# A change to a kernel

A Trainium2 kernel in raw Bass. Each change is traced through the code before it is run; then its result is given, and at the end why.

## The inputs

From the reference program:

~~~python
D_MODEL = 1024
BATCH = 1
SEQ = 512
DEPTH = 2
HEAD_DIM = 64
ROT_DIM = HEAD_DIM // 4
ROPE_THETA = 500000.0
NORM_EPS = 1e-6
Q_BLOCK = 128
D_FF = 2816
SB_HEADS = 4
NSA_HEADS = 8
NSA_GROUPS = 2
NSA_HPG = NSA_HEADS // NSA_GROUPS
NSA_CMP_LEN = 32
NSA_CMP_STRIDE = 16
NSA_CMP_HIDDEN = 2 * HEAD_DIM
NSA_SEL_LEN = 64
NSA_SEL_N = 16
NSA_WINDOW = 512
NSA_FORCED_SCORE = 1.0e4
DSA_HEADS = 4
DSA_IDX_HEADS = 8
DSA_IDX_DIM = 32
DSA_IDX_ROT = DSA_IDX_DIM // 4
DSA_TOPK = 256
SB_W = SB_HEADS * HEAD_DIM
NSA_QW = NSA_HEADS * HEAD_DIM
NSA_KVW = NSA_GROUPS * HEAD_DIM
DSA_QW = DSA_HEADS * HEAD_DIM
IN_WIDTHS = (SB_W, SB_W, SB_W,
             NSA_QW, NSA_KVW, NSA_KVW, NSA_KVW, NSA_KVW, NSA_KVW, NSA_KVW, 3 * NSA_HEADS,
             DSA_QW, HEAD_DIM, HEAD_DIM, DSA_IDX_HEADS * DSA_IDX_DIM, DSA_IDX_DIM, DSA_IDX_HEADS)
D_IN = sum(IN_WIDTHS)
DEPTH_2 = 1
HEADS_PER_GROUP = 8
DILATED_GROUPS = ((128, 1), (512, 4), (2048, 16))
N_GROUPS = len(DILATED_GROUPS)
def setup_inputs(seed=0):
    out = dict(first_inputs(seed))
    for name, value in second_inputs(seed + 1).items():
        if name != "x":
            out[name + "_2"] = value
    return out
def setup_inputs(seed=0):
    import zlib
    import numpy as np
    out = dict(_drawn_inputs(seed))
    spreads = {}
    factors = {'ffn1_norm': 2.922,
     'nsa_q_norm': 8.0,
     'nsa_k_norm': 8.0,
     'dsa_q_norm': 8.0,
     'dsa_k_norm': 8.0,
     'ffn2_norm': 4.012,
     'b_glu_2': 24.033,
     'b_conv_ln_2': 24.805,
     'rel_bias_table_2': 8.0,
     'g_pre_mix_2': 8.0,
     'b_dw_2': 31.689,
     'g_conv_ln_2': 8.0,
     'b_conv_out_2': 37.349,
     'g_post_mix_2': 8.0,
     'g_pre_ffn_2': 7.27,
     'g_post_ffn_2': 8.0}
    for name, (base, spread) in spreads.items():
        noise = np.random.default_rng([zlib.crc32(name.encode()), seed]).standard_normal(out[name].shape)
        drawn = base * np.exp(spread * noise) if base else spread * noise
        out[name] = jnp.asarray(drawn.astype(out[name].dtype))
    for name, factor in factors.items():
        out[name] = (out[name] * factor).astype(out[name].dtype)
    return out
~~~

## The kernel

This version passes the check below. Parts that the changes do not touch are left out, as marked.

~~~python
import math
import itertools
from contextlib import ExitStack
import numpy as np
import concourse.bass as bass
from concourse import mybir
P = 128
F32 = mybir.dt.float32
F32R = mybir.dt.float32r
ALU = mybir.AluOpType
ACT = mybir.ActivationFunctionType
AX = mybir.AxisListType
D, S, L = 1024, 512, 2
KD = D // P
# ... lines 15 to 20 left out
UNIT = 8 * P
SLOTS = 4
AHEAD = 3
GATE_UNITS, GATE_SLOTS = 16, 2
FFN_UNITS = 2 * FT + KD * 3
HD, G, SB_H = 64, 2, 4
STRIDE, NC = 16, 32
IDX_D = 32
# ... lines 29 to 31 left out
NG, NH2, CW = 3, 8, 31
CU = S + CW - 1
BW = 640
B2_WIDTHS = dict(b_value=KD, b_gate=KD, b_dw=KD, w_dw=KD * CW, g_ln=KD, b_ln=KD, b_conv_out=KD, g_post_mix=KD, g_post_ffn=KD)
B2 = {n: (sum(list(B2_WIDTHS.values())[:i]), w) for i, (n, w) in enumerate(B2_WIDTHS.items())}
B2_COLS = sum(B2_WIDTHS.values())
SBUF_END = 229344
class Place:
    def __init__(self, nc, start):
        self.nc, self.at, self.most = nc, start, start
    def tensor(self, name, cols, dtype=F32):
        t = self.nc.alloc_sbuf_tensor_at(name, [P, cols], dtype, offset=self.at)
        self.at += -(-cols * 4 // 32) * 32
        assert self.at <= 229368, (name, self.at)
        return t
def program(nc, A, out, layers=L, dumps=()):
    n_units = A["units"].shape[0]
    fixed = Place(nc, 16512)
# ... lines 50 to 52 left out
    h_hi = fixed.tensor("h_hi", KD * S, F32R)
    h_lo = fixed.tensor("h_lo", KD * S, F32R)
    raw = [fixed.tensor(f"unit_raw{s}", UNIT) for s in range(SLOTS)]
    w_hi, w_lo = [], []
    for i in range(SLOTS):
        if i == GATE_SLOTS:
            w_idle_at = fixed.at
        w_hi.append(fixed.tensor(f"unit_hi{i}", UNIT, F32R))
        w_lo.append(fixed.tensor(f"unit_lo{i}", UNIT, F32R))
    cst = fixed.tensor("constants", A["constants"].shape[1])
    gains = fixed.tensor("gains", A["gains"].shape[1])
# ... lines 64 to 69 stand in the diff
    ident, ones = cst[:, 0:P], cst[:, P:2 * P]
    inv_d_sq = cst[:, 2 * P:3 * P]
    inv_d = inv_d_sq[:, 0:1]
    arena = fixed.at
# ... lines 74 to 83 left out
    o_lo = part3.tensor("o_lo", KD * S, F32R)
    m_hi = part3.tensor("m_hi", KD * S, F32R)
    m_lo = part3.tensor("m_lo", KD * S, F32R)
# ... lines 87 to 119 left out
    cmp_t, gate_z = idle.tensor("cmp_t", 256), idle.tensor("gate_z", S)
# ... lines 121 to 146 left out
    b2 = nc.alloc_sbuf_tensor_at("block2_columns", [P, B2_COLS], F32, offset=SBUF_END - B2_COLS * 4)
# ... lines 148 to 152 left out
    u_conv = blk.tensor("u_conv", KD * CU)
    merge = Place(nc, blk.at)
    m_lo2 = merge.tensor("m_lo2", KD * S, F32R)
    ya = nc.alloc_sbuf_tensor_at("ya", [P, KD * S], F32, offset=merge.at)
    m_hi2 = merge.tensor("m_hi2", KD * S, F32R)
    c_hi_at = merge.at
# ... lines 159 to 165 stand in the diff
    o_hi2 = split_o.tensor("o_hi2", 4 * S, F32R)
    v2 = blk.tensor("v2", TB * NG * 512)
    qk = [blk.tensor(f"qk{i}", 6 * S) for i in range(2)]
# ... lines 169 to 173 left out
    y_mix = nc.alloc_sbuf_tensor_at("y_mix", [P, KD * S], F32, offset=c_hi_at)
    x_kept = nc.dram_tensor("x_kept", (P, KD * S), F32, kind="Internal").ap()
    gates_kept = nc.dram_tensor("gates_kept", (GATE_UNITS, P, S), F32, kind="Internal").ap()
    bias_once = nc.dram_tensor("bias_once", (NG * NH2, BW), F32, kind="Internal").ap()
    bias_dram = nc.dram_tensor("bias_rows", (NG * NH2, P * BW), F32, kind="Internal").ap()
    def bc(name, i):
        return b2[:, B2[name][0] + i:B2[name][0] + i + 1]
    def tile(t, k, n=S):
        return t[:, k * n:(k + 1) * n]
    bank = [nc.alloc_psum_tensor(f"bank{i}", [P, S], F32) for i in range(8)]
# ... lines 184 to 188 left out
    unit_hi, unit_lo, unit_used = sem("unit_hi_done"), sem("unit_lo_done"), sem("unit_used")
    arrived, released = sem("arrived"), sem("released")
    passed = sem("passed")
    gate_sent = sem("gate_sent")
    stored, x_final, x_final_pool = sem("stored"), sem("x_final"), sem("x_final_pool")
# ... lines 194 to 200 stand in the diff
              "cmp_exp cmp_sub merged_o o_hi o_lo o_tr sig branches part_sum m_val m_hi m_lo "
              "silu prod act_hi act_lo x_new sq zeroed ssq_add").split():
        s[n] = sem(n)
# ... lines 204 to 206 left out
    def fence(e, f):
        e.drain().then_inc(arrived, 1)
        if e is nc.gpsimd:
            e.wait_ge(arrived, 4 * f + 4)
            e.sem_inc(passed, 1)
# ... lines 212 to 214 left out
        e.sem_inc(passed, 1)
    def split_hi(act, r, u):
        act.wait_ge(raw_full[u % SLOTS], 16 * (r + u // SLOTS + 1))
        if not isinstance(r, int) or r * SLOTS + u >= SLOTS:
            act.wait_ge(unit_used, SLOTS * r + u - (SLOTS - 1) + 1)
        nc.scalar.activation(w_hi[u % SLOTS][:], raw[u % SLOTS][:], ACT.Copy).then_inc(unit_hi, 1)
    def split_lo(dve, r, u):
        dve.wait_ge(unit_hi, SLOTS * r + u + 1)
        nc.vector.tensor_tensor(w_lo[u % SLOTS][:], raw[u % SLOTS][:], w_hi[u % SLOTS][:].bitcast(F32),
                                ALU.subtract).then_inc(unit_lo, 1)
    def three(out_ap, w_h, w_l, r_h, r_l, first, last):
        nc.tensor.matmul(out_ap, w_h, r_h, start=first, stop=False)
        nc.tensor.matmul(out_ap, w_h, r_l, start=False, stop=False)
        return nc.tensor.matmul(out_ap, w_l, r_h, start=False, stop=last)
    def unit_product(pe, r, u, dst, hi, lo, k0=0, n=8, first=True, last=True, late=None, each=None):
        pe.wait_ge(unit_lo, SLOTS * r + u + 1)
        for k in range(n):
            w = slice(k * P, (k + 1) * P)
            if late is not None and k == n - 1:
                pe.wait_ge(late, n)
            if each is not None:
                pe.wait_ge(each, k + 1)
            mm = three(dst, w_hi[u % SLOTS][:, w], w_lo[u % SLOTS][:, w], tile(hi, k0 + k), tile(lo, k0 + k),
                       first and k == 0, last and k == n - 1)
        mm.then_inc(unit_used, 1)
    SPREAD_AT = 5
    def unit_part(pe, r, u, dst, first, end):
        if first == 0:
            pe.wait_ge(unit_lo, SLOTS * r + u + 1)
        for k in range(first, end):
            w = slice(k * P, (k + 1) * P)
            mm = three(dst[:], w_hi[u % SLOTS][:, w], w_lo[u % SLOTS][:, w], tile(h_hi, k), tile(h_lo, k), k == 0, k == KD - 1)
        if end == KD:
            mm.then_inc(unit_used, 1)
# ... lines 249 to 255 left out
    def sum_pe(pe):
        pe.wait_ge(consts_loaded, 16)
        for b in range(TB):
            mm = nc.tensor.matmul(bank[7][:, b:b + 1], ssq[:, b * P:(b + 1) * P], inv_d, start=True, stop=True)
        mm.then_inc(s["stat_sum"], 1)
# ... lines 261 to 275 left out
    def stats_dve(dve, use):
        dve.wait_ge(s["stat_std"], use + 1)
        nc.vector.reciprocal(tiny[:, 4:4 + TB], tiny[:, 0:TB]).then_inc(s["stat_rs"], 1)
        dve.wait_ge(s["stat_rs"], use + 1)
        for b in range(TB):
            nc.vector.tensor_scalar(diag[:, b * P:(b + 1) * P], ident, tiny[:, 4 + b:5 + b], None,
                                    ALU.mult).then_inc(s["stat_diag"], 1)
        dve.wait_ge(s["rstd"], use + 1)
    def scaled_hi(act, xk, hk, gain):
        nc.scalar.activation(hk, xk, ACT.Copy, scale=gain).then_inc(s["h_hi"], 1)
# ... lines 286 to 289 left out
    def ffn_pe(pe, f, r, post=False):
# ... lines 291 to 336 left out
    def ffn_act(act, f, r, g=None, last=False):
# ... lines 338 to 363 left out
    def ffn_dve(dve, f, r, g=None, last=False):
# ... lines 365 to 369 left out
        dve.sem_inc(s["x_new"], 2)
# ... lines 371 to 420 left out
            nc.gpsimd.tensor_tensor(ssq[:], ssq[:], sq[m % 2][:], ALU.add).then_inc(s["ssq_add"], 1)
# ... lines 422 to 424 left out
    def natural_unit(pe, r, u, banks, k0, nk, cols, first, last, read=None):
# ... lines 426 to 603 left out
    def mix1_dve(dve, f, r):
# ... lines 605 to 643 left out
        for u in range(32):
# ... lines 645 to 667 left out
            for c in range(3):
                for pair, at in enumerate((14, 15)):
# ... lines 670 to 675 left out
                    for b in blocks:
                        last = normalise(4 * c + b, zn[b], every, n, gn[:, c * 512:c * 512 + n * HD],
                                         cos16[:, b * 16:(b + 1) * 16], sin16[:, b * 16:(b + 1) * 16])
                        if c == 2:
                            link(last)
                            last = rope(zn[b][:, 128:512], every, 12, IDX_D, 4, cos8[:, b * 8:(b + 1) * 8], sin8[:, b * 8:(b + 1) * 8])
# ... lines 682 to 732 left out
        b, at = divmod(q, JOBS)
        uses = [("turn", *tile_of(q))] if tile_of(q) else []
# ... lines 735 to 757 left out
    gate_pieces, gate_end, at = {}, {0: -1}, 24 + GATE_FIRST
# ... lines 759 to 790 left out
    def mix2_pe(pe, f, r):
# ... lines 792 to 807 left out
        def turn(n, kb):
            pe.wait_ge(s["job_exp"], 4 * n + 4)
            dst = ring(("turn", n, kb))
            for c in range(4):
                mm = nc.tensor.transpose(dst[:, c * P:(c + 1) * P], prob[n % 2][:, c * S + kb * P:c * S + (kb + 1) * P], ident)
            mm.then_inc(s["ring_in"], 1)
# ... lines 814 to 840 left out
        def index(b, h):
            n, rows = (b + 1) * P, slice(32 * (h % 4), 32 * (h % 4) + 32)
            nc.tensor.matmul(ring(("index", b, h))[:, 0:n], heads_t[rows, (9 + h // 4) * S + b * P:(9 + h // 4) * S + (b + 1) * P],
                             heads_t[rows, 11 * S:11 * S + n], start=True, stop=True).then_inc(s["ring_in"], 1)
# ... lines 845 to 955 left out
            nc.scalar.activation(qk_hi_tile(t), tile(heads_t, t), ACT.Copy).then_inc(s["split_hi"], 1)
# ... lines 957 to 971 left out
                src = arrives(("turn", *tile_of(q)))
# ... lines 973 to 1099 left out
                dve.sem_inc(s["o_out"], 1)
# ... lines 1101 to 1122 left out
            nc.vector.tensor_tensor(tile(qk_lo, t), tile(heads_t, t), qk_hi_tile(t).bitcast(F32), ALU.subtract).then_inc(s["split_lo"], 1)
        dve.wait_ge(s["split_hi"], 10)
        nc.vector.tensor_tensor(kc_lo[:], kc_t[:], kc_hi[:].bitcast(F32), ALU.subtract).then_inc(s["split_lo"], 1)
# ... lines 1126 to 1181 left out
    def mix3_act(act, f, r, gn_col, l):
        def gates_in(m):
            if m == 0:
                act.wait_ge(gate_sent, 16 * GATE_UNITS * l + 16 * GATE_UNITS)
            act.dma_start(sig_ab[m % 2][:].rearrange("p (e t) -> p e t", e=2),
                          gates_kept[2 * m:2 * m + 2].rearrange("e p t -> p e t")).then_inc(s[f"sig_in{m % 2}"], 16)
# ... lines 1188 to 1208 left out
            nc.scalar.activation(tile(m_hi, m), val[0][:], ACT.Copy).then_inc(s["m_hi"], 1)
# ... lines 1210 to 1229 left out
        dve.sem_inc(s["x_new"], 2)
# ... lines 1231 to 1233 left out
            nc.vector.tensor_tensor(tile(o_lo, t), tile(o_t, t), tile(o_hi, t).bitcast(F32), ALU.subtract).then_inc(s["o_lo"], 1)
# ... lines 1235 to 1250 left out
            nc.vector.tensor_tensor(sig_c[m % 3][:], sig_c[m % 3][:], branch_bank(m, 2)[:], ALU.mult).then_inc(s["branches"], 1)
# ... lines 1252 to 1254 left out
            nc.vector.tensor_tensor(val[0][:], part[0][:], sig_c[m % 3][:], ALU.add).then_inc(s["m_val"], 1)
            dve.wait_ge(s["m_hi"], m + 1)
            nc.vector.tensor_tensor(tile(m_lo, m), val[0][:], tile(m_hi, m).bitcast(F32), ALU.subtract).then_inc(s["m_lo"], 1)
# ... lines 1258 to 1266 left out
                nc.vector.tensor_tensor(x[:, a], x[:, a], bank[3 + t % 2][:], ALU.add).then_inc(s["x_new"], 1)
# ... lines 1268 to 1272 left out
    def bias_rows_pe(pe):
        pe.wait_ge(s["bias_tab_in"], 32)
        for g in range(NG):
# ... lines 1276 to 1278 left out
            nc.tensor.matmul(bank[2 * g + 1][0:NH2, 0:P], lhs, hot[:, 512:BW], start=True, stop=True).then_inc(s["bias_mm"], 1)
    def bias_loads_act(act):
        act.dma_start(bias_tab[0:33, :], A["bias_table"]).then_inc(s["bias_tab_in"], 16)
        act.dma_start(one_hot[0:33, :], A["bias_one_hot"]).then_inc(s["bias_tab_in"], 16)
    def bias_rows_act(act):
        for g in range(NG):
            act.wait_ge(s["bias_mm"], g + 1)
            row = bias_row[0:NH2, g * BW:(g + 1) * BW]
            nc.scalar.activation(row[:, 0:512], bank[2 * g][0:NH2, :], ACT.Copy)
            nc.scalar.activation(row[:, 512:BW], bank[2 * g + 1][0:NH2, 0:P], ACT.Copy).then_inc(s["bias_out_a"], 1)
    def bias_rows_pool(pool):
        for g in range(NG):
            pool.wait_ge(s["bias_out_a"], g + 1)
            pool.dma_start(bias_once[g * NH2:(g + 1) * NH2], bias_row[0:NH2, g * BW:(g + 1) * BW]).then_inc(bias_made, 16)
    def bias_copies_pool(pool, l):
        n = NG * NH2 // L
        pool.wait_ge(bias_made, 16 * NG)
        rows = bias_once[bass.ds(n * l, n)].unsqueeze(1).to_broadcast([n, P, BW])
# ... lines 1297 to 1302 stand in the diff
    def job2(n):
        return n // 8, n // 4, n % 4
    def qk_tile(p, h, i):
        return slice(64 * (h % 2), 64 * (h % 2) + 64), qk[p % 2], i * S
    def blk1_pe(pe, f, r):
        pe.wait_ge(s["h_lo"], 2)
# ... lines 1309 to 1368 left out
        def slot(p, t):
            if 0 <= t - 2 < 8:
                pv(8 * p + t - 2)
            if t < 8:
                sc(8 * p + t)
            if 0 <= t - 1 < 8:
                tr(8 * p + t - 1)
        for p in range(PAIRS):
            for i in range(6):
                u = 28 + 6 * p + i
                pe.wait_ge(s["v_out"], 3 * TB)
                if 6 * p + i >= 2:
                    pe.wait_ge(s["qk_out"], 6 * p + i - 1)
                pe.wait_ge(unit_lo, SLOTS * r + u + 1)
                for k in range(KD):
                    w = slice(k * P, (k + 1) * P)
                    mm = three(bank[i % 2][:], w_hi[u % SLOTS][:, w], w_lo[u % SLOTS][:, w], tile(h_hi, k), tile(h_lo, k),
                               k == 0, k == KD - 1)
                    if k == 3 and p > 0:
                        slot(p - 1, 2 * i)
# ... lines 1389 to 1396 stand in the diff
        stats_act(act, 0, eps_col[:, 0:1])
        for u in range(12):
            split_hi(act, r, u + AHEAD)
            if u >= 8:
                act.wait_ge(unit_used, SLOTS * r + u + 1 + 1)
                for k in (2 * u - 16, 2 * u - 15):
                    act.wait_ge(s["h_f32"], k + 1)
                    nc.scalar.activation(tile(h_hi, k), val[k % 2][:], ACT.Copy).then_inc(s["h_hi"], 1)
            if u % 4 == 3:
                g = u // 4
                act.wait_ge(s["stat_rs"], 1)
                act.wait_ge(unit_used, SLOTS * r + u + 1 + 1)
# ... lines 1409 to 1412 left out
        for u in range(12, 28):
            c, j = divmod(u - 12, 2)
            split_hi(act, r, u + AHEAD)
            if j == 1:
                act.wait_ge(unit_used, SLOTS * r + u + 1 + 1)
# ... lines 1418 to 1420 left out
        def slot(p, t):
            if not 1 <= t <= 8:
                return
            n = 8 * p + t - 1
            b = n % 4
            (c0, c1, c2), width = spans(b)
            act.wait_ge(s["job_red"], n + 1)
            if n >= 1:
                act.wait_ge(s["job_tr"], n)
            nc.scalar.activation(prob2[:, 0:width], neg_s2[:, 0:width], ACT.Exp, scale=-1.0, bias=neg_m2[:, n:n + 1],
                                 accum_out=den2[:, n:n + 1]).then_inc(s["job_exp"], 1)
            act.wait_ge(s["job_tr"], n + 1)
            if n >= 1:
                act.wait_ge(s["job_pv"], n)
            for g, (at, w) in enumerate((c0, c1, c2)):
                a = nc.scalar.activation(prob_t2[:, at:at + w], bank[5 + g][:, 0:w], ACT.Copy)
            a.then_inc(s["pt_out"], 1)
        for p in range(PAIRS):
            for i in range(6):
                u = 28 + 6 * p + i
                split_hi(act, r, u + AHEAD)
                if p > 0:
                    slot(p - 1, 2 * i)
                act.wait_ge(unit_used, SLOTS * r + u + 1 + 1)
                if p >= 2 and i == 0:
                    act.wait_ge(s["job_pv"], 8 * (p - 1))
                nc.scalar.activation(qk[p % 2][:, i * S:(i + 1) * S], bank[i % 2][:], ACT.Copy,
# ... lines 1448 to 1455 stand in the diff
        nc.vector.tensor_copy(ssq[:], bank[6][:]).then_inc(s["rs_out"], 1)
        dve.wait_ge(s["rs_out"], 1)
        def normalised(k):
            if k >= 2:
                dve.wait_ge(s["h_lo"], k - 1)
            g = 3 * L * KD + k
            nc.vector.scalar_tensor_tensor(out=val[k % 2][:], in0=tile(x, k), scalar=gains[:, g:g + 1], in1=ssq[:],
                                           op0=ALU.mult, op1=ALU.mult).then_inc(s["h_f32"], 1)
        def normalised_lo(k):
            dve.wait_ge(s["h_hi"], k + 1)
            nc.vector.tensor_tensor(tile(h_lo, k), val[k % 2][:], tile(h_hi, k).bitcast(F32), ALU.subtract).then_inc(s["h_lo"], 1)
        taps = [(c, k) for c in range(KD) for k in range(CW)]
        at = [0]
        def convolve(count, tiles):
            while count > 0 and at[0] < len(taps) and taps[at[0]][0] < tiles:
                c, k = taps[at[0]]
                u0 = c * CU
                w = bc("w_dw", c * CW + k)
                if at[0] > 0:
                    dve.wait_ge(s["conv"], at[0])
                if k == 0:
                    dve.wait_ge(s["glu"], c + 1)
                    ins = nc.vector.tensor_scalar(val[0][:], u_conv[:, u0:u0 + S], w, bc("b_dw", c), ALU.mult, ALU.add)
                else:
                    dst = val[0][:] if k < CW - 1 else u_conv[:, u0 + CW - 1:u0 + CU]
                    ins = nc.vector.scalar_tensor_tensor(out=dst, in0=u_conv[:, u0 + k:u0 + k + S], scalar=w, in1=val[0][:],
                                                         op0=ALU.mult, op1=ALU.add)
                ins.then_inc(s["conv"], 1)
                at[0] += 1
                count -= 1
# ... lines 1486 to 1504 left out
        def slot(p, t):
            if 0 <= t - 2 < 8:
                n = 8 * p + t - 2
                _, h, b = job2(n)
                dve.wait_ge(s["job_pv"], n + 1)
                nc.vector.reciprocal(rden2[:, n:n + 1], den2[:, n:n + 1]).then_inc(s["dve_step"], 1)
                dve.wait_ge(s["dve_step"], n + 1)
                nc.vector.tensor_scalar(o2[:, b * 512 + h * HD:b * 512 + (h + 1) * HD], o_bank, rden2[:, n:n + 1], None,
                                        ALU.mult).then_inc(s["o_out"], 1)
            if t < 8:
                n = 8 * p + t
                _, h, b = job2(n)
                dve.wait_ge(s["job_sc"], n + 1)
                dve.wait_ge(bias_in[h % 2], 16 * 3 * (h // 2 + 1))
                if n >= 1:
                    dve.wait_ge(s["job_exp"], n)
                for g, (c0, w) in enumerate(spans(b)[0]):
                    off = (256, 768, 1280)[g]
                    ins = nc.vector.tensor_tensor_reduce(out=neg_s2[:, c0:c0 + w], in0=bank[2 + g][:, 0:w],
                                                         in1=bias_t[h % 2][:, off - w:off], scale=-1.0, scalar=3e38,
                                                         op0=ALU.add, op1=ALU.min, accum_out=neg_m3[:, g:g + 1])
                ins.then_inc(s["job_parts"], 1)
                dve.wait_ge(s["job_parts"], n + 1)
                nc.vector.tensor_reduce(neg_m2[:, n:n + 1], neg_m3[:, 0:3], AX.X, ALU.min).then_inc(s["job_red"], 1)
                dve.wait_ge(s["job_red"], n + 1)
        for p in range(PAIRS):
            for i in range(6):
                u = 28 + 6 * p + i
                split_lo(dve, r, u + AHEAD)
                for half in range(2):
# ... lines 1535 to 1543 stand in the diff
        pool.wait_ge(bias_stored, 16 * L)
        for h in range(NH2):
            if h >= 2:
                pool.wait_ge(s["job_red"], 4 * (h - 1))
            for g in range(NG):
                src = bias_dram[g * NH2 + h][P - 1:P - 1 + P * (BW - 1)].rearrange("(a w) -> a w", w=BW - 1)
# ... lines 1550 to 1636 stand in the diff
            if m >= 2:
                act.wait_ge(s["sq_summed"], m - 1)
            nc.scalar.activation(sq[m % 2][:], tile(y_mix, m), ACT.Square).then_inc(s["sq"], 1)
        stats_act(act, 1, eps_col[:, 0:1], bank[5])
        for k in range(KD):
            act.wait_ge(s["x_post"], k + 1)
            g = (3 * L + 1) * KD + k
            scaled_hi(act, tile(x, k), tile(h_hi, k), gains[:, g:g + 1])
            if k >= 2:
                act.wait_ge(s["sq_summed"], KD - 1 + k - 1)
# ... lines 1647 to 1654 stand in the diff
            nc.vector.tensor_tensor(tile(o_lo2, t), bank[t % 2][:], tile(o_hi2, t).bitcast(F32), ALU.subtract).then_inc(s["o_lo"], 1)
        dve.wait_ge(s["mean"], 1)
# ... lines 1657 to 1665 stand in the diff
                    dve.wait_ge(s["c_lo"], k - 1)
                nc.vector.scalar_tensor_tensor(out=val[k % 2][:], in0=u_conv[:, k * CU + CW - 1:(k + 1) * CU],
                                               scalar=bc("g_ln", k), in1=bank[6][:], op0=ALU.mult, op1=ALU.mult).then_inc(s["c_norm"], 1)
            if k >= 1:
# ... lines 1670 to 1696 stand in the diff
                if k >= 2:
                    dve.wait_ge(s["x_post"], k - 1)
                nc.vector.scalar_tensor_tensor(out=val[k % 2][:], in0=tile(y_mix, k), scalar=bc("g_post_mix", k), in1=bank[6][:],
                                               op0=ALU.mult, op1=ALU.mult).then_inc(s["y_norm"], 1)
# ... lines 1701 to 1703 left out
    def blk2_pool(pool, f):
        fence(pool, f)
        nc.gpsimd.memset(ssq[:], 0.0).then_inc(s["ssq_add"], 2)
        sum_squares(pool)
        for k in range(KD):
            pool.wait_ge(s["y_norm"], k + 1)
            nc.gpsimd.tensor_tensor(tile(x, k), tile(x, k), val[k % 2][:], ALU.add).then_inc(s["x_post"], 1)
# ... lines 1711 to 1725 left out
    PER_LAYER, PHASES = 52, 5
    R2, F2 = L * PER_LAYER, L * PHASES
    with nc.Block() as block:
        @block.sync
        def _(sp):
# ... lines 1731 to 1738 left out
            with sp.Fori(1, n_units // SLOTS) as r:
                for q in range(SLOTS):
                    sp.wait_ge(unit_lo, SLOTS * r + q - (SLOTS - 1))
# ... lines 1742 to 1750 left out
        def _(pe):
            pe.sem_inc(unit_used, 1)
            bias_rows_pe(pe)
            with pe.Fori(0, L) as l:
                r, f = l * PER_LAYER, l * PHASES
                ffn_pe(pe, f, r)
                mix1_pe(pe, f + 1, r + 17)
                mix2_pe(pe, f + 2, r + 25)
# ... lines 1759 to 1766 stand in the diff
            bias_rows_act(act)
            act.wait_ge(gains_loaded, 16)
            for m in range(KD):
                act.wait_ge(loaded[m // 2], 16)
                scaled_hi(act, tile(x, m), tile(h_hi, m), gains[:, m:m + 1])
                if m >= 3:
                    act.wait_ge(s["ssq_add"], m - 2)
                nc.scalar.activation(sq[m % 2][:] if m else ssq[:], tile(x, m), ACT.Square).then_inc(s["sq"], 1)
# ... lines 1775 to 1778 left out
            with act.Fori(0, L) as l:
                r, f = l * PER_LAYER, l * PHASES
                ffn_act(act, f, r, 3 * KD * l + KD)
                mix1_act(act, f + 1, r + 17, l)
                mix2_act(act, f + 2, r + 25, l)
# ... lines 1784 to 1791 stand in the diff
            nc.vector.memset(eps_col[:, 1:2], LN_EPS)
            dve.wait_ge(gains_loaded, 16)
            for m in range(KD):
                dve.wait_ge(loaded[m // 2], 16)
                scaled_lo(dve, tile(x, m), tile(h_hi, m), tile(h_lo, m), gains[:, m:m + 1], m + 1)
                if m == 1:
                    split_lo(dve, 0, 0)
                if m >= 1:
                    dve.wait_ge(s["sq"], m + 1)
                    if m >= 2:
                        dve.wait_ge(s["ssq_add"], m - 1)
                    nc.vector.tensor_tensor(ssq[:], ssq[:], sq[m % 2][:], ALU.add).then_inc(s["ssq_add"], 1)
# ... lines 1804 to 1806 left out
            with dve.Fori(0, L) as l:
                r, f = l * PER_LAYER, l * PHASES
                ffn_dve(dve, f, r, 3 * KD * l + KD)
                mix1_dve(dve, f + 1, r + 17)
                mix2_dve(dve, f + 2, r + 25)
# ... lines 1812 to 1819 stand in the diff
            with pool.Fori(0, L) as l:
                f = l * PHASES
                ffn_pool(pool, f)
# ... lines 1823 to 1833 left out
def whole_units(w):
    return column_tiles(w).reshape(-1, P, UNIT)
def gate_up_units(w):
    return w.reshape(KD, P, 2, FT, P).transpose(3, 2, 1, 0, 4).reshape(2 * FT, P, UNIT)
def down_units(w):
    tiles = column_tiles(w)
# ... lines 1840 to 1843 left out
def natural_units(w):
    q = w.shape[1] // 512
    return w.reshape(4, 2, P, q, 512).transpose(3, 0, 2, 1, 4).reshape(4 * q, P, UNIT)
# ... lines 1847 to 1852 left out
def mixer_units(a, l):
    w, parts, at = a["w_in"][l], {}, 0
# ... lines 1855 to 1867 left out
    branches = whole_units(np.concatenate([a["w_br_a"][l], heads_b, a["w_br_c"][l]], 0))
    merge = [gates[2, :2]]
# ... lines 1870 to 1874 left out
def block2_units(a):
    w = a["w_in_2"][0]
    aw = NG * NH2 * HD
    q, k, v = w[:, :aw], w[:, aw:2 * aw], w[:, 2 * aw:3 * aw]
    glu, ga, gc = w[:, 3 * aw:3 * aw + 2 * D], w[:, 3 * aw + 2 * D:3 * aw + 3 * D], w[:, 3 * aw + 3 * D:]
    glu = whole_units(glu).reshape(2, KD, P, UNIT).transpose(1, 0, 2, 3).reshape(2 * KD, P, UNIT)
# ... lines 1881 to 1888 stand in the diff
    w2 = a["nsa_cmp_w2"][l].transpose(1, 0, 2).reshape(P, 2 * HD)
    pos = a["nsa_cmp_pe"][l].reshape(2, 2, STRIDE, HD).transpose(3, 0, 1, 2).reshape(HD, 4 * STRIDE)
    return np.concatenate([np.broadcast_to(row, (P, len(row))), w2, np.concatenate([pos, pos])], 1)
def rope_table(pos, rot):
    inv = (np.float32(500000.0) ** (-np.arange(0, rot, 2, dtype=np.float32) / np.float32(rot))).astype(np.float32)
# ... lines 1894 to 1953 left out
~~~

## The check

Each version is built for the chip and then run in the instruction-level simulator with its race detector on. The run must end, and the outputs must be finite and agree with the reference within bounds. A version can fail by a data race, a semaphore race, a deadlock, NaN or inf, wrong values, a read of memory that it has not written, or a refusal by the build. The simulator fills memory that was never written with NaN and refuses most reads of bytes that still belong to an earlier tile.

## Change 1, to the kernel above

~~~diff
--- before.py
+++ after.py
@@ -64,6 +64,7 @@
     tiny = fixed.tensor("norm_small", 8)
     eps_col = fixed.tensor("eps_col", 2)
     val = [fixed.tensor(f"val{i}", S) for i in range(2)]
+    sq_at = fixed.at
     sq = [fixed.tensor(f"sq{i}", S) for i in range(2)]
     ssq = fixed.tensor("ssq", S)
     diag = val[0]
@@ -159,7 +160,8 @@
     c_hi = merge.tensor("c_hi", KD * S, F32R)
     c_lo = merge.tensor("c_lo", KD * S, F32R)
     o_lo2 = nc.alloc_sbuf_tensor_at("o_lo2", [P, 4 * S], F32R, offset=merge.at)
-    sig2 = [merge.tensor(f"sig2_{i}", S) for i in range(2)]
+    sig2 = [merge.tensor(f"sig2_{i}", 2 * S) for i in range(3)]
+    sig2.append(nc.alloc_sbuf_tensor_at("sig2_3", [P, 2 * S], F32, offset=sq_at))
     part2_ = [merge.tensor(f"part2_{i}", S) for i in range(2)]
     o2 = blk.tensor("o2", TB * NH2 * HD)
     split_o = Place(nc, blk.at)
@@ -194,7 +196,7 @@
     bias_made, bias_stored = sem("bias_made"), sem("bias_stored")
     bias_in = [sem(f"bias_in{i}") for i in range(2)]
     s = {}
-    for n in ("gains_in bias_tab_in bias_mm bias_out_a bias_out_v glu qk_out o_out conv job_parts mean centred c_norm c_val c_hi c_lo ya_out x_post y_norm "
+    for n in ("gains_in bias_tab_in bias_mm bias_out_a bias_out_v glu qk_out o_out conv job_parts mean centred c_norm c_val c_hi c_lo ya_out x_post y_norm sig_kept "
               "sq_summed stat_sum stat_std stat_rs stat_diag rstd h_f32 h_hi h_lo "
               "dve_step x_val x_hi x_lo pad sb_out v_out t_out turned roped small_out hid cmp_mm cmp_keys cmp_turned mixer_in zn head_sum head_std gates vcb_zero x_sent x_back gate_z ab_scaled sig_in0 sig_in1 "
               "job_red job_sc job_exp job_tr job_pv pt_out ring_in ring_out o_part gate up sig_ab rs_out hid_n hid_tr split_hi split_lo coef cmp_scaled sb_z sb_sp sb_c sb_w sb_o sb_d sb_zm sb_abs sb_e sb_ln idx_acc "
@@ -1297,6 +1299,12 @@
         pool.dma_start(bias_dram[bass.ds(n * l, n)].rearrange("h (a w) -> h a w", w=BW), rows).then_inc(bias_stored, 16)
     PAIRS = NH2 // 2
     VB = ([0, 1, 2, 3], [4, 5, 6, 7], [0, 1, 2, 3])
+    GATES2, TAIL_FIRST = 8, 28 + 6 * PAIRS
+    BLK1_GROUPS, BLK2_GROUPS = 15, 7
+    TAIL_SLOTS = 10
+    SENT_BASE = 16 * GATE_UNITS * L
+    def tail_slots(e, k):
+        return [t for t in range(TAIL_SLOTS) if (2 * t + 1) * KD * GATES2 // (2 * TAIL_SLOTS) == KD * e + k]
     def spans(b):
         n0, n = min(b + 1, 2) * P, (b + 1) * P
         return ((0, n0), (n0, n), (n0 + n, n)), n0 + 2 * n
@@ -1389,8 +1397,21 @@
                 mm.then_inc(unit_used, 1)
                 if p > 0:
                     slot(p - 1, 2 * i + 1)
-        for t in range(10):
-            slot(PAIRS - 1, t)
+        for e in range(GATES2):
+            u = TAIL_FIRST + e
+            if e < 2:
+                pe.wait_ge(s["qk_out"], 6 * PAIRS - 1 + e)
+            else:
+                pe.wait_ge(s["gate_z"], e - 1)
+            pe.wait_ge(unit_lo, SLOTS * r + u + 1)
+            for k in range(KD):
+                w = slice(k * P, (k + 1) * P)
+                mm = three(bank[e % 2][:], w_hi[u % SLOTS][:, w], w_lo[u % SLOTS][:, w], tile(h_hi, k), tile(h_lo, k),
+                           k == 0, k == KD - 1)
+                if k == KD - 1:
+                    mm.then_inc(unit_used, 1)
+                for t in tail_slots(e, k):
+                    slot(PAIRS - 1, t)
     def blk1_act(act, f, r):
         fence(act, f)
         act.dma_start(b2[:], A["block2_columns"]).then_inc(s["mixer_in"], 16)
@@ -1448,8 +1469,17 @@
                                      scale=QS if i % 2 == 0 else 1.0).then_inc(s["qk_out"], 1)
                 if p > 0:
                     slot(p - 1, 2 * i + 1)
-        for t in range(10):
-            slot(PAIRS - 1, t)
+        act.wait_ge(s["glu"], KD)
+        for e in range(GATES2):
+            u = TAIL_FIRST + e
+            split_hi(act, r, u + AHEAD)
+            for k in range(KD):
+                for t in tail_slots(e, k):
+                    slot(PAIRS - 1, t)
+            act.wait_ge(unit_used, SLOTS * r + u + 1 + 1)
+            if e >= 2:
+                act.wait_ge(gate_sent, SENT_BASE + 16 * (e - 1))
+            nc.scalar.activation(sq[e % 2][:], bank[e % 2][:], ACT.Copy).then_inc(s["gate_z"], 1)
     def blk1_dve(dve, f, r):
         fence(dve, f)
         stats_dve(dve, 0)
@@ -1535,9 +1565,12 @@
                     if p > 0:
                         slot(p - 1, 2 * i + half)
                     convolve(3, KD)
-        for t in range(10):
-            slot(PAIRS - 1, t)
-            convolve(3, KD)
+        for e in range(GATES2):
+            split_lo(dve, r, TAIL_FIRST + e + AHEAD)
+            for k in range(KD):
+                for t in tail_slots(e, k):
+                    slot(PAIRS - 1, t)
+                    convolve(3, KD)
         convolve(1000, KD)
     def blk1_pool(pool, f):
         fence(pool, f)
@@ -1550,87 +1583,154 @@
                 lo = 256 if g == 0 else 0
                 off = (0, 256, 768)[g]
                 pool.dma_start(bias_t[h % 2][:, off:off + 512 - lo], src[:, lo:512]).then_inc(bias_in[h % 2], 16)
+        for e in range(GATES2):
+            pool.wait_ge(s["gate_z"], e + 1)
+            if e >= 1:
+                pool.wait_ge(gate_sent, SENT_BASE + 16 * e)
+            pool.dma_start(gates_kept[e], sq[e % 2][:]).then_inc(gate_sent, 16)
+    CONV_UNIT = (8, 9, 12, 15, 16, 17, 18, 19)
+    GATES_AT = {2: (10, 11), 3: (13, 14)}
+    GATE_BANKS = ((2, 3), (4, 0), (2, 3), (4, 0))
+    MIX_FIRST = 20
+    def conv_bank(m):
+        return bank[(1, 5)[m % 2]]
+    def sig_of(m):
+        return sig2[m % 2 if m not in (4, 5) else m - 2]
     def blk2_pe(pe, f, r):
+        unit_product(pe, r, 0, bank[2][:], h_hi, h_lo)
         fence(pe, f)
-        for k in range(KD):
-            mm = nc.tensor.matmul(bank[5][:], inv_d_sq, u_conv[:, k * CU + CW - 1:(k + 1) * CU], start=(k == 0), stop=(k == KD - 1))
-        mm.then_inc(s["mean"], 1)
-        for t in range(4):
+        def turn(t):
             if t >= 2:
                 pe.wait_ge(s["o_lo"], t - 1)
             for b in range(TB):
                 mm = nc.tensor.transpose(bank[t % 2][:, b * P:(b + 1) * P], o2[:, b * 512 + t * P:b * 512 + (t + 1) * P], ident)
             mm.then_inc(s["o_tr"], 1)
-        pe.wait_ge(s["o_lo"], 4)
-        for u in range(4):
+        def attention_out(u, no, banks, free):
             pe.wait_ge(unit_lo, SLOTS * r + u + 1)
             for i in range(2):
-                if 2 * u + i >= 2:
-                    pe.wait_ge(s["ya_out"], 2 * u + i - 1)
+                if free[i]:
+                    pe.wait_ge(s["ya_out"], free[i])
                 for k in range(4):
+                    if no == 0 and i == 0:
+                        pe.wait_ge(s["o_lo"], max(k, 1) + 1)
                     w = slice((4 * i + k) * P, (4 * i + k + 1) * P)
-                    mm = three(bank[i][:], w_hi[u][:, w], w_lo[u][:, w], tile(o_hi2, k), tile(o_lo2, k), k == 0, k == 3)
+                    mm = three(bank[banks[i]][:], w_hi[u % SLOTS][:, w], w_lo[u % SLOTS][:, w], tile(o_hi2, k), tile(o_lo2, k), k == 0, k == 3)
             mm.then_inc(unit_used, 1)
-            if u == 2:
-                pe.wait_ge(s["ssq_add"], 2 + KD)
-                sum_pe(pe)
+        turn(0)
+        turn(1)
+        for k in range(KD):
+            mm = nc.tensor.matmul(bank[5][:], inv_d_sq, u_conv[:, k * CU + CW - 1:(k + 1) * CU], start=(k == 0), stop=(k == KD - 1))
+        mm.then_inc(s["mean"], 1)
+        turn(2)
+        turn(3)
+        attention_out(1, 0, (3, 4), (0, 0))
+        attention_out(2, 1, (0, 1), (0, 0))
+        pe.wait_ge(s["ssq_add"], 2 + KD)
+        sum_pe(pe)
+        pe.wait_ge(s["ya_out"], 2)
+        unit_part(pe, r, 3, bank[3], 0, SPREAD_AT)
         spread_pe(pe, 0)
-        pe.wait_ge(s["ya_out"], KD)
-        with pe.Fori(0, 2) as i:
-            for t in range(4):
-                pe.wait_ge(s["m_val"], 4 * i + t + 1)
-                for j in range(3):
-                    hi, lo = (c_hi, c_lo) if j == 2 else (h_hi, h_lo)
-                    if j == 2:
-                        pe.wait_ge(s["c_lo"], KD)
-                    unit_product(pe, r + 1 + 3 * i, 3 * t + j, bank[3 * (t % 2) + j][:], hi, lo)
+        unit_part(pe, r, 3, bank[3], SPREAD_AT, KD)
+        attention_out(4, 2, (4, 0), (2, 3))
+        attention_out(5, 3, (1, 5), (4, 4))
+        pe.wait_ge(s["ya_out"], 5)
+        unit_product(pe, r, 6, bank[4][:], h_hi, h_lo)
+        pe.wait_ge(s["ya_out"], 6)
+        unit_product(pe, r, 7, bank[0][:], h_hi, h_lo)
+        for m in range(KD):
+            for j, u in enumerate(GATES_AT.get(m, ())):
+                pe.wait_ge(s["sig"], 2 * m - 4 + j + 1)
+                unit_product(pe, r, u, bank[GATE_BANKS[m][j]][:], h_hi, h_lo)
+            if m < 2:
+                pe.wait_ge(s["ya_out"], 7 + m)
+            else:
+                pe.wait_ge(s["branches"], m - 1)
+            unit_product(pe, r, CONV_UNIT[m], conv_bank(m)[:], c_hi, c_lo, each=s["c_lo"] if m == 0 else None)
         pe.wait_ge(s["m_lo"], KD - 1)
         for m in range(KD):
             pe.wait_ge(s["x_new"], m + 1)
-            unit_product(pe, r + 7 + m // 4, m % 4, bank[6 + m % 2][:], m_hi2, m_lo2, late=s["m_lo"])
+            unit_product(pe, r, MIX_FIRST + m, bank[6 + m % 2][:], m_hi2, m_lo2, late=s["m_lo"])
             if m >= 1:
                 tile_sum_pe(pe, m - 1, KD + m, bank[5], s["sq_summed"])
         tile_sum_pe(pe, KD - 1, 2 * KD, bank[5], s["stat_sum"])
         spread_pe(pe, 1)
     def blk2_act(act, f, r):
+        def gates_in(m):
+            act.dma_start(sig_of(m)[:].rearrange("p (e t) -> p e t", e=2),
+                          gates_kept[2 * m - 8:2 * m - 6].rearrange("e p t -> p e t")).then_inc(s[f"sig_in{m % 2}"], 16)
         fence(act, f)
         for t in range(4):
             act.wait_ge(s["o_tr"], t + 1)
             nc.scalar.activation(tile(o_hi2, t), bank[t % 2][:], ACT.Copy).then_inc(s["o_hi"], 1)
+        act.wait_ge(gate_sent, SENT_BASE + 16 * GATES2)
         def square(k):
             act.wait_ge(s["centred"], k + 1)
             act.wait_ge(s["ssq_add"], k + 1)
             nc.scalar.activation(sq[k % 2][:], u_conv[:, k * CU + CW - 1:(k + 1) * CU], ACT.Square).then_inc(s["sq"], 1)
-        def attention_out(u):
+        def attention_out(u, no, banks):
             act.wait_ge(unit_used, SLOTS * r + u + 1 + 1)
             for i in range(2):
-                nc.scalar.activation(tile(ya, 2 * u + i), bank[i][:], ACT.Copy).then_inc(s["ya_out"], 1)
-        split_hi(act, r, AHEAD)
-        for u, tiles in enumerate(((0, 1, 2), (3, 4, 5), (6, 7))):
-            for k in tiles:
-                square(k)
-            attention_out(u)
-            split_hi(act, r, u + 1 + AHEAD)
+                nc.scalar.activation(tile(ya, 2 * no + i), bank[banks[i]][:], ACT.Copy).then_inc(s["ya_out"], 1)
+        def sigmoids(m):
+            if m < 4:
+                act.wait_ge(unit_used, SLOTS * r + (GATES_AT[m][1] if m in GATES_AT else 7) + 1 + 1)
+                if m >= 2:
+                    act.wait_ge(s["branches"], m - 1)
+                for j in range(2):
+                    nc.scalar.activation(sig_of(m)[:, j * S:(j + 1) * S], bank[GATE_BANKS[m][j]][:], ACT.Sigmoid).then_inc(s["sig"], 1)
+            else:
+                act.wait_ge(s[f"sig_in{m % 2}"], 16 * (m // 2 - 1))
+                nc.scalar.activation(sig_of(m)[:], sig_of(m)[:], ACT.Sigmoid).then_inc(s["sig_kept"], 1)
+        split_hi(act, r, 3)
+        for k in range(KD):
+            square(k)
+            if k == 4:
+                attention_out(1, 0, (3, 4))
+                split_hi(act, r, 4)
+        gates_in(4)
+        attention_out(2, 1, (0, 1))
+        split_hi(act, r, 5)
         stats_act(act, 0, eps_col[:, 1:2])
+        gates_in(5)
+        split_hi(act, r, 6)
         for k in range(KD):
             act.wait_ge(s["c_norm"], k + 1)
             nc.scalar.activation(val[k % 2][:], val[k % 2][:], ACT.Silu, bias=bc("b_ln", k)).then_inc(s["c_val"], 1)
             act.wait_ge(s["c_val"], k + 1)
             nc.scalar.activation(tile(c_hi, k), val[k % 2][:], ACT.Copy).then_inc(s["c_hi"], 1)
-            if k == 0:
-                attention_out(3)
-        with act.Fori(0, 2) as i:
-            for t in range(4):
-                for j in range(3):
-                    split_hi(act, r + 1 + 3 * i, 3 * t + j + AHEAD)
-                    if j < 2:
-                        act.wait_ge(unit_used, SLOTS * (r + 1 + 3 * i) + 3 * t + j + 1 + 1)
-                        act.wait_ge(s["branches"], 4 * i + t + 1)
-                        nc.scalar.activation(sig2[j][:], bank[3 * (t % 2) + j][:], ACT.Sigmoid).then_inc(s["sig"], 1)
-                act.wait_ge(s["m_val"], 4 * i + t + 3)
-                nc.scalar.activation(m_hi2[:, bass.ds(4 * i * S + t * S, S)], val[t % 2][:], ACT.Copy).then_inc(s["m_hi"], 1)
+            if k == 1:
+                split_hi(act, r, 7)
+            if k == 4:
+                attention_out(4, 2, (4, 0))
+                split_hi(act, r, 8)
+            if k == 7:
+                attention_out(5, 3, (1, 5))
+                split_hi(act, r, 9)
+                split_hi(act, r, 10)
+        act.wait_ge(unit_used, SLOTS * r + 3 + 1 + 1)
+        sigmoids(0)
+        sigmoids(1)
+        for u in range(8, MIX_FIRST):
+            split_hi(act, r, u + AHEAD)
+            m = CONV_UNIT.index(u) if u in CONV_UNIT else None
+            if m in GATES_AT:
+                sigmoids(m)
+            if u == 10:
+                sigmoids(4)
+                sigmoids(5)
+            if u == 13:
+                gates_in(6)
+            if u == 14:
+                sigmoids(6)
+            if u == 16:
+                gates_in(7)
+            if u == 17:
+                sigmoids(7)
+            if m is not None:
+                act.wait_ge(s["m_val"], m + 1)
+                nc.scalar.activation(tile(m_hi2, m), val[m % 2][:], ACT.Copy).then_inc(s["m_hi"], 1)
         for m in range(KD):
-            split_hi(act, r + 7 + m // 4, m % 4 + AHEAD)
+            split_hi(act, r, MIX_FIRST + m + AHEAD)
             act.wait_ge(s["x_new"], m + 3)
             if m == 0:
                 act.wait_ge(s["ssq_add"], KD + 2)
@@ -1647,8 +1747,6 @@
             nc.scalar.activation(sq[k % 2][:], tile(x, k), ACT.Square).then_inc(s["sq"], 1)
     def blk2_dve(dve, f, r):
         fence(dve, f)
-        dve.sem_inc(s["m_val"], 2)
-        dve.sem_inc(s["branches"], 1)
         dve.sem_inc(s["x_new"], 2)
         for t in range(4):
             dve.wait_ge(s["o_hi"], t + 1)
@@ -1657,9 +1755,10 @@
         for k in range(KD):
             uk = u_conv[:, k * CU + CW - 1:(k + 1) * CU]
             nc.vector.tensor_tensor(uk, uk, bank[5][:], ALU.subtract).then_inc(s["centred"], 1)
-        for u in range(AHEAD):
-            split_lo(dve, r, u + AHEAD)
-        stats_dve(dve, 0)
+        for u in range(3, 7):
+            split_lo(dve, r, u)
+            if u == 5:
+                stats_dve(dve, 0)
         for k in range(KD + 1):
             if k < KD:
                 if k >= 2:
@@ -1670,27 +1769,31 @@
                 dve.wait_ge(s["c_hi"], k)
                 nc.vector.tensor_tensor(tile(c_lo, k - 1), val[(k - 1) % 2][:], tile(c_hi, k - 1).bitcast(F32),
                                         ALU.subtract).then_inc(s["c_lo"], 1)
-            if k == 0:
-                split_lo(dve, r, 2 * AHEAD)
-        with dve.Fori(0, 2) as i:
-            for t in range(4):
-                for j in range(3):
-                    split_lo(dve, r + 1 + 3 * i, 3 * t + j + AHEAD)
-                dve.wait_ge(unit_used, SLOTS * (r + 1 + 3 * i) + 3 * t + 3 + 1)
-                dve.wait_ge(s["sig"], 8 * i + 2 * t + 2)
-                a = bass.ds(4 * i * S + t * S, S)
-                nc.vector.tensor_tensor(part2_[0][:], sig2[0][:], ya[:, a], ALU.mult)
-                nc.vector.scalar_tensor_tensor(out=part2_[1][:], in0=bank[3 * (t % 2) + 2][:], scalar=b2[:, bass.ds(B2["b_conv_out"][0] + 4 * i + t, 1)],
-                                               in1=sig2[1][:], op0=ALU.add, op1=ALU.mult).then_inc(s["branches"], 1)
-                dve.wait_ge(s["branches"], 4 * i + t + 2)
-                nc.vector.tensor_tensor(val[t % 2][:], part2_[0][:], part2_[1][:], ALU.add).then_inc(s["m_val"], 1)
-                dve.wait_ge(s["m_hi"], 4 * i + t + 1)
-                nc.vector.tensor_tensor(m_lo2[:, a], val[t % 2][:], m_hi2[:, a].bitcast(F32), ALU.subtract).then_inc(s["m_lo"], 1)
-        with dve.Fori(0, 2) as i:
-            for t in range(4):
-                split_lo(dve, r + 7 + i, t + AHEAD)
-                dve.wait_ge(unit_used, SLOTS * (r + 7 + i) + t + 1 + 1)
-                nc.vector.tensor_copy(y_mix[:, bass.ds(4 * i * S + t * S, S)], bank[6 + t % 2][:]).then_inc(s["x_new"], 1)
+            if k in (3, 6):
+                split_lo(dve, r, 7 + k // 6)
+        split_lo(dve, r, 9)
+        split_lo(dve, r, 10)
+        for u in range(8, MIX_FIRST):
+            split_lo(dve, r, u + AHEAD)
+            if u not in CONV_UNIT:
+                continue
+            m = CONV_UNIT.index(u)
+            dve.wait_ge(unit_used, SLOTS * r + u + 1 + 1)
+            if m < 4:
+                dve.wait_ge(s["sig"], 2 * m + 2)
+            else:
+                dve.wait_ge(s["sig_kept"], m - 3)
+            nc.vector.tensor_tensor(part2_[0][:], sig_of(m)[:, 0:S], tile(ya, m), ALU.mult)
+            nc.vector.scalar_tensor_tensor(out=part2_[1][:], in0=conv_bank(m)[:], scalar=bc("b_conv_out", m),
+                                           in1=sig_of(m)[:, S:2 * S], op0=ALU.add, op1=ALU.mult).then_inc(s["branches"], 1)
+            dve.wait_ge(s["branches"], m + 1)
+            nc.vector.tensor_tensor(val[m % 2][:], part2_[0][:], part2_[1][:], ALU.add).then_inc(s["m_val"], 1)
+            dve.wait_ge(s["m_hi"], m + 1)
+            nc.vector.tensor_tensor(tile(m_lo2, m), val[m % 2][:], tile(m_hi2, m).bitcast(F32), ALU.subtract).then_inc(s["m_lo"], 1)
+        for m in range(KD):
+            split_lo(dve, r, MIX_FIRST + m + AHEAD)
+            dve.wait_ge(unit_used, SLOTS * r + MIX_FIRST + m + 1 + 1)
+            nc.vector.tensor_copy(tile(y_mix, m), bank[6 + m % 2][:]).then_inc(s["x_new"], 1)
         stats_dve(dve, 1)
         for k in range(KD + 1):
             if k < KD:
@@ -1759,8 +1862,8 @@
                 mix3_pe(pe, f + 3, r + 29)
                 ffn_pe(pe, f + 4, r + 35)
             blk1_pe(pe, F2, R2)
-            blk2_pe(pe, F2 + 1, R2 + 13)
-            ffn_pe(pe, F2 + 2, R2 + 22, post=True)
+            blk2_pe(pe, F2 + 1, R2 + BLK1_GROUPS)
+            ffn_pe(pe, F2 + 2, R2 + BLK1_GROUPS + BLK2_GROUPS, post=True)
         @block.scalar
         def _(act):
             bias_loads_act(act)
@@ -1784,8 +1887,8 @@
                 mix3_act(act, f + 3, r + 29, 3 * KD * l + 2 * KD, l)
                 ffn_act(act, f + 4, r + 35, 3 * KD * l + 3 * KD)
             blk1_act(act, F2, R2)
-            blk2_act(act, F2 + 1, R2 + 13)
-            ffn_act(act, F2 + 2, R2 + 22, last=True)
+            blk2_act(act, F2 + 1, R2 + BLK1_GROUPS)
+            ffn_act(act, F2 + 2, R2 + BLK1_GROUPS + BLK2_GROUPS, last=True)
         @block.vector
         def _(dve):
             nc.vector.memset(eps_col[:, 0:1], EPS)
@@ -1812,8 +1915,8 @@
                 mix3_dve(dve, f + 3, r + 29, 3 * KD * l + 2 * KD)
                 ffn_dve(dve, f + 4, r + 35, 3 * KD * l + 3 * KD)
             blk1_dve(dve, F2, R2)
-            blk2_dve(dve, F2 + 1, R2 + 13)
-            ffn_dve(dve, F2 + 2, R2 + 22, last=True)
+            blk2_dve(dve, F2 + 1, R2 + BLK1_GROUPS)
+            ffn_dve(dve, F2 + 2, R2 + BLK1_GROUPS + BLK2_GROUPS, last=True)
         @block.gpsimd
         def _(pool):
             bias_rows_pool(pool)
@@ -1881,8 +1984,11 @@
     qk = np.stack([whole_units(q).reshape(NG, NH2 // 2, P, UNIT), whole_units(k).reshape(NG, NH2 // 2, P, UNIT)], 1)
     qk = qk.transpose(2, 0, 1, 3, 4).reshape(-1, P, UNIT)
     ao = column_tiles(a["w_attn_out_2"][0]).reshape(4, 2, P, 4, P).transpose(0, 2, 1, 3, 4).reshape(4, P, UNIT)
-    merge = np.stack([whole_units(ga), whole_units(gc), whole_units(a["w_conv_out_2"][0])], 1).reshape(-1, P, UNIT)
-    return [natural_units(v), glu, qk, ao, merge, whole_units(a["w_mix_out_2"][0])]
+    ga, gc, conv = whole_units(ga), whole_units(gc), whole_units(a["w_conv_out_2"][0])
+    tail = np.stack([ga[4:], gc[4:]], 1).reshape(-1, P, UNIT)
+    merge = np.stack([ga[0], ao[0], ao[1], gc[0], ao[2], ao[3], ga[1], gc[1], conv[0], conv[1], ga[2], gc[2], conv[2], ga[3], gc[3],
+                      *conv[3:]])
+    return [natural_units(v), glu, qk, tail, merge, whole_units(a["w_mix_out_2"][0])]
 def mixer_gains(a, l):
     q, k, dq, dk = a["nsa_q_norm"][l], a["nsa_k_norm"][l], a["dsa_q_norm"][l], a["dsa_k_norm"][l]
     row = np.concatenate([q] * 8 + [k[1]] * 2 + [k[2]] * 2 + [dq] * 4 + [dk] * 2 + [k[0]] * 2)
~~~

### Trace

1. Hunks in order.
 - `sq_at` marks where `sq` starts.
 - `sig2` becomes three [P,1024] tiles plus `sig2_3` laid over `sq`.
 - Semaphore `sig_kept` is added.
 - New constants: GATES2=8, TAIL_FIRST=52, groups 15 and 7, SENT_BASE=512, `tail_slots`.
 - The blk1 tail on PE, ACT and DVE gains 8 gate units (banks 0/1, `gate_z`, `sq`).
 - Pool sends them to `gates_kept` with `gate_sent`.
 - blk2 is rewritten on PE, ACT and DVE: new unit order, banks 0-5, kept gates through `sig_in0/1`, and the `sem_inc` seeds of `m_val` and `branches` removed.
 - Group offsets become 15 and 22.
 - `block2_units` is reordered.

2. Unit order. `tail` is ga4,gc4,…,ga7,gc7, which is 8 units, so blk1 has 12+16+24+8=60, or 15 groups. `merge` lists ga0,ao0,ao1,gc0,ao2,ao3,ga1,gc1 (0-7), conv0 8, conv1 9, ga2/gc2 10/11, conv2 12, ga3/gc3 13/14, conv3..7 15-19. This matches `CONV_UNIT` and `GATES_AT`. Adding 8 mix units gives 28, or 7 groups. The total of 22 is the old 13+9, so the FFN keeps its start.

3. Are all splits made once and in order? blk1 ends at 59+3=62, which is blk2's units 0-2. ACT then splits 3; 4 (k=4); 5; 6; 7 (k=1); 8 (k=4); 9 and 10 (k=7); 11..22; 23..30. DVE does 3-6, then `7 + k // 6` gives 7 and 8, then 9, 10, 11..22, 23..30. The sequences are identical.

4. Space. Relative to `blk`'s start, `u_conv` is 8*542*4=17344. Four 16384 tiles make 82880, sig2 12288 and part2_ 4096, ending at 99264. The blk1 plan holds 17344+8192+24576+24576=74688 in printed lines. The job buffers (`neg_s2`, `prob2`, `prob_t2` at 1280 columns, two `bias_t` at 1280) would add 25600, reaching 100288. Their allocation lines and `blk`'s start are left out, so the fit is likely but not proved.

5. Tail interleave. `(2t+1)*64//20` gives 3,9,16,22,28,35,41,48,54,60, so t=0 is at e=0,k=3, t=5 at e=4,k=3, t=9 at e=7,k=4. All ten slots occur once. PE e=0 waits `qk_out` 23, the evacuation of bank 0 at i=4; e=1 waits 24; e=2 waits `gate_z` 1. Slots fall inside an accumulation, but the printed job banks are 2-7, not 0/1, so `first_mm` there cannot clear these bits.

6. Can the tail deadlock? ACT's split of u+3 waits for unit u-1. PE finishes e-1 with slots of e-1, whose needs (`job_red`, `pt_out`) come from ACT and DVE slots of the same or an earlier e, which stand before that split. ACT's slot t needs PE's `tr(t-1)` from the same e and DVE's slot t-1. ACT evacuates e only after its slots. No cycle appears at e=0, 4 or 7.

7. `sq` as staging. ACT e=2 waits `gate_sent` 512+16, the store of e=0; Pool e waits 512+16e, so one store is in flight and the count is exact. The base is 16*16*2=512 from two layers. Pool reaches the stores after h=7 waits `job_red` 24, met before p=3's jobs begin. The added `act.wait_ge(s["glu"], KD)` covers any earlier use of `sq` by the GLU.

8. Do `sig_in0/1` already hold counts from mix3? Waits such as `stats_dve(dve, 0)` recur with use 0 in both blk1 and blk2, so the `s` semaphores must restart at each fence; the clearing lines are left out. In blk2, m=4 waits 16 on `sig_in0` before `gates_in(6)` is issued; m=6 waits 32. `sig_in1` is likewise. The Trainium skill, on DMA semaphores, warns that two transfers in flight sharing one semaphore can fill each other's count; here the pairs are separated.

9. Pre-fence unit 0: `unit_product(pe, r, 0, bank[2][:], ...)`. Does DVE still read bank 2? Its score reads of job 31 precede `job_red` 32, then exp, then `pt_out`, which the last `pv` in PE's stream needs. That orders the score reads, provided the left-out `pv` has the wait its operand requires. `o_bank` is not printed; were it in bank 2, DVE's last scaling could collide. The free columns are in bank 2 or 5, and bank 5 fits the order copy-then-`pv`. This stays a residual risk.

10. blk2 front. turn(2) and turn(3) wait `o_lo` 1 and 2. Unit 1 writes banks 3,4 with `o_lo` 2,2,3,4, so unit 2 into banks 0,1 follows `o_lo` 4. Unit 3 into bank 3 waits `ya_out` 2. Unit 4 into banks 4,0 waits 2 and 3; unit 5 into banks 1,5 waits 4. Bank 5 held the mean: `ya_out` 4 comes after all eight `square`s, each behind `centred`. Unit 6 (bank 4) waits 5, unit 7 (bank 0) waits 6. All match their evacuations.

11. Deadlock in the front. PE stops inside unit 3 at the spread; DVE has done splits 3-5, then stats, needing ACT's stats, which follow units 1 and 2 only. ACT's split 7 needs unit 3, complete after the spread. DVE's k=3 needs split 7, made at ACT's k=1. ACT k=4 needs unit 4, whose split preceded stats. ACT k=7 needs units 5 and 6, split already. DVE then does 9 and 10. It advances.

12. Merge. Unit 8 waits `ya_out` 7 and `c_lo` k+1; unit 9 waits 8; m=2 waits `branches` 1, freeing bank 1. Units 10/11 wait `sig` 1/2 (banks 2/3), 13/14 wait 3/4 (banks 4/0). ACT `sigmoids(2)` waits unit 11 and `branches` 1; m=3 waits unit 14 and 2. With the seeds removed, DVE waits `branches` m+1 and ACT `m_val` m+1: counts agree at m=0, 3, 7. `sig_kept` is m-3, which is 1..4 in the order 4,5,6,7.

13. Overlays. `o_lo2` (8192 bytes) lies exactly under sig2_0 and sig2_1, first written after unit 7, past unit 5's reads. sig2_3 is loaded after stats, whose sum followed `ssq_add` 10, so Pool's reads of `sq` are over; the next `sq` write follows `x_new`, after DVE's m=5. `gates_in(6)` at u=13 comes after `m_val` 3, so m=2's reader of sig2_0 is done; `gates_in(7)` after `m_val` 4. `ya` tile m is read before `m_hi2` tile m is written; unit 8 or 9 orders its arrival. `m_lo2` over `o_hi2` is written only after unit 8.

14. Mix. Bank 6 was last read by `c_norm`, before `c_lo` 8. Bank 5 (m=7) is read before `m_lo` 8, which `late` awaits ahead of `tile_sum_pe`. `y_mix` over `c_hi` follows the last conv unit. `x_new` keeps its seed of 2.

15. Weighing. No printed line shows a fault. The riskiest new accesses are the kept-gate load into `sq`, closed by `stats_act` behind `ssq_add` 2+KD, and the pre-fence write of bank 2, which rests on the unseen `o_bank`; if that fails, it would be a bank race. The forecast is a pass.

Verdict before the run: it passes the check (chance of passing: 80 in 100).

### Result

The version passed the check.

## Why change 1 passed

A near version failed with a data race:

~~~text
RaceCondition: Single-core race (core 0)
READ(sig2_0_154) without proper synchronization with prior op WRITE(sig2_0_154) which is Activation instruction #1720, but this READ is only synchronized with Activation instructions through #1719.
Prior Instruction I-11387 : ACT Activation wait:S[branches]>=1 out=[dt.float32@sig2_0_154_set:[[1024, 128], [1, 512]]] in=[dt.float32@bank2_set:[[512, 128], [1, 512]], 0, 1, 0] func=ActivationFunctionType.Sigmoid  update:S[sig]++1
[cut]
~~~

From that version to this one:

~~~diff
--- before.py
+++ after.py
@@ -197,5 +197,5 @@
     bias_in = [sem(f"bias_in{i}") for i in range(2)]
     s = {}
-    for n in ("gains_in bias_tab_in bias_mm bias_out_a bias_out_v glu qk_out o_out conv job_parts mean centred c_norm c_val c_hi c_lo ya_out x_post y_norm "
+    for n in ("gains_in bias_tab_in bias_mm bias_out_a bias_out_v glu qk_out o_out conv job_parts mean centred c_norm c_val c_hi c_lo ya_out x_post y_norm sig_kept "
               "sq_summed stat_sum stat_std stat_rs stat_diag rstd h_f32 h_hi h_lo "
               "dve_step x_val x_hi x_lo pad sb_out v_out t_out turned roped small_out hid cmp_mm cmp_keys cmp_turned mixer_in zn head_sum head_std gates vcb_zero x_sent x_back gate_z ab_scaled sig_in0 sig_in1 "
@@ -1595,6 +1595,4 @@
     def conv_bank(m):
         return bank[(1, 5)[m % 2]]
-    def sig_count(m):
-        return 2 * m + 2 if m < 4 else 8 + m - 3
     def sig_of(m):
         return sig2[m % 2 if m not in (4, 5) else m - 2]
@@ -1683,5 +1681,5 @@
             else:
                 act.wait_ge(s[f"sig_in{m % 2}"], 16 * (m // 2 - 1))
-                nc.scalar.activation(sig_of(m)[:], sig_of(m)[:], ACT.Sigmoid).then_inc(s["sig"], 1)
+                nc.scalar.activation(sig_of(m)[:], sig_of(m)[:], ACT.Sigmoid).then_inc(s["sig_kept"], 1)
         split_hi(act, r, 3)
         for k in range(KD):
@@ -1782,5 +1780,8 @@
             m = CONV_UNIT.index(u)
             dve.wait_ge(unit_used, SLOTS * r + u + 1 + 1)
-            dve.wait_ge(s["sig"], sig_count(m))
+            if m < 4:
+                dve.wait_ge(s["sig"], 2 * m + 2)
+            else:
+                dve.wait_ge(s["sig_kept"], m - 3)
             nc.vector.tensor_tensor(part2_[0][:], sig_of(m)[:, 0:S], tile(ya, m), ALU.mult)
             nc.vector.scalar_tensor_tensor(out=part2_[1][:], in0=conv_bank(m)[:], scalar=bc("b_conv_out", m),
~~~

The fragile place is the count that DVE waits on before reading `sig_of(m)`. ACT does not run the sigmoids in tile order: tiles 0 and 1 first, tiles 4 and 5 at `u == 10`, tile 2 at unit 12, tile 6 at `u == 14`, tile 3 at unit 15, tile 7 at `u == 17`.

In the near version every one of them raised `sig`. Tiles 0 and 1 brought it to 4, and the kept tiles 4 and 5 to 6. DVE's wait for tile 2 was `2 * m + 2`, which is 6, so it was already met before tile 2's own sigmoids. The message names that write: a Sigmoid from `bank2` into `sig2_0` with `branches` >= 1, which is `sigmoids(2)`, first half. DVE was ordered only through #1719, likely the `split_hi` just ahead. Tile 3 waited for 8 where its second sigmoid was increment 11, also too low (not run as a separate failure).

The passing version gives tiles 4 to 7 their own `sig_kept`, waited at `m - 3`. `sig` then counts tiles 0 to 3 only, in order, so 6 and 8 mean tiles 2 and 3 are complete. The rule comes from the code and the message: a count proves the write behind a particular increment of that semaphore only if that increment must have landed for the threshold to be met, and here tile 2's need not have landed at 6.

On a chip. No chip run of this version is shown, and a pass in the simulator leaves that open.

The trace in hindsight. The forecast was right. Step 12 came closest: "`sig_kept` is m-3, which is 1..4 in the order 4,5,6,7" is correct, as are its PE waits on `sig` 1 to 4. It never set DVE's `2 * m + 2` beside ACT's order, in which tiles 4 and 5 precede tiles 2 and 3, so the reason for the second semaphore was missed, and step 15 named other accesses as riskiest.



Steps 4 (the job buffers' size), 8 (semaphores restarting at fences) and 9 (`o_bank`) rested on left-out lines or a guess. The pass settles the fit and, for the simulated run, the doubt about a bank 2 race.

To carry over. When a change makes one engine produce tiles out of index order, list the increments of each semaphore in issue order and check every threshold against that list; here tiles 4 and 5 ahead of 2 and 3 made the thresholds `2 * m + 2` on a shared `sig` too low for tiles 2 and 3.
